# A change to a kernel

A Trainium2 kernel in raw Bass. Each change is traced through the code before it is run; then its result is given, and at the end why.

## The inputs

From the reference program:

~~~python
D_MODEL = 1024
BATCH = 1
SEQ = 512
DEPTH = 2
N_MIXERS = 3
ROPE_THETA = 500000.0
NORM_EPS = 1e-6
BLOCK = 128
NEG_INF = -1e30
SWA_HEADS = 16
SWA_KV_HEADS = 4
SWA_HEAD_DIM = D_MODEL // SWA_HEADS
SWA_GROUP = SWA_HEADS // SWA_KV_HEADS
SWA_WINDOW = 128
SWA_ROT = SWA_HEAD_DIM // 4
RWKV_HEAD_DIM = 64
RWKV_HEADS = D_MODEL // RWKV_HEAD_DIM
RWKV_DECAY_LORA = 64
RWKV_A_LORA = 64
RWKV_GATE_LORA = 160
RWKV_GN_EPS = 64e-5
MLA_HEADS = 16
MLA_NOPE = 64
MLA_ROPE = 32
MLA_V = 64
MLA_Q_LORA = 384
MLA_KV_LORA = 256
FFN_DIM = 2816
CONV_WIDTH = 3
F32 = jnp.float32
DEPTH_2 = 1
N_MEM = 256
A_HEADS = 4
A_HEAD_DIM = 64
A_V_DIM = 2 * A_HEAD_DIM
B_GROUPS = ((128, 1), (512, 4), (2048, 16))
B_HEADS_PER_GROUP = 4
B_HEAD_DIM = 128
C_HEADS = 4
C_HEAD_DIM = 128
N_BRANCHES = 3
BRANCH_WIDTH = 512
D_FF = -(-8 * D_MODEL // (3 * 256)) * 256
Q_BLOCK = 128
EPS = 1e-6
ALIBI_MAX_BIAS = 8.0
A_QK_COLS = A_HEADS * 2 * A_HEAD_DIM
A_V_COLS = A_HEADS * A_V_DIM
D_IN = sum(IN_SIZES)
def setup_inputs(seed=0):
    out = dict(first_inputs(seed))
    for name, value in second_inputs(seed + 1).items():
        if name != "x":
            out[name + "_2"] = value
    return out
def setup_inputs(seed=0):
    import zlib
    import numpy as np
    out = dict(_drawn_inputs(seed))
    spreads = {}
    factors = {'swa_q_gain': 6.419,
     'swa_k_gain': 5.587,
     'swa_sinks': 8.0,
     'rwkv_w1': 4.434,
     'rwkv_w2': 4.402,
     'rwkv_lnx_b': 7.229,
     'norm_mix_2': 4.928,
     'b_gate_2': 8.0,
     'a_q_norm_2': 8.0,
     'a_k_norm_2': 8.0,
     'a_lambda_q2_2': 44.368,
     'a_lambda_k2_2': 200.0,
     'a_subln_2': 29.43,
     'b_q_norm_2': 8.0,
     'b_k_norm_2': 8.0,
     'mem_norm_2': 8.0,
     'c_q_norm_2': 8.0,
     'c_k_norm_2': 8.0,
     'norm_ffn_2': 5.373}
    for name, (base, spread) in spreads.items():
        noise = np.random.default_rng([zlib.crc32(name.encode()), seed]).standard_normal(out[name].shape)
        drawn = base * np.exp(spread * noise) if base else spread * noise
        out[name] = __import__('jax').numpy.asarray(drawn.astype(out[name].dtype))
    for name, factor in factors.items():
        out[name] = (out[name] * factor).astype(out[name].dtype)
    return out
~~~

## The kernel

This version passes the check below. Parts that the changes do not touch are left out, as marked.

~~~python
import math
from contextlib import ExitStack
import numpy as np
import concourse.bass as bass
from concourse import mybir
F32 = mybir.dt.float32
F32R = mybir.dt.float32r
ALU = mybir.AluOpType
ACT = mybir.ActivationFunctionType
AX = mybir.AxisListType
P = 128
T = 512
D = 1024
KT = D // P
TT = T // P
FFN = 2816
FT = FFN // P
N_MEM = 256
# ... lines 19 to 23 left out
C = 64
# ... lines 25 to 78 left out
    before, upto = [], []
# ... lines 80 to 83 left out
    after = [np.where(half_ == q, i > t, i < t) for q in range(2)]
# ... lines 85 to 103 left out
CONST_SIZE = [sum(CONST_W[n] for n in s) for s in CONST_SETS]
# ... lines 105 to 110 left out
    def inc(self, ins, name):
        assert self.names[self.n % len(self.names)] == name, (name, self.names[self.n % len(self.names)])
        ins.then_inc(self.sem, 1)
        self.n += 1
    def wait(self, eng, j, name):
        eng.wait_ge(self.sem, j * len(self.names) + self.index[name] + 1)
# ... lines 117 to 119 left out
def build(nc, ctx, x_in, mem_in, w_in, vec_in, row_in, const_in, small_in, x_spill, out):
# ... lines 121 to 134 left out
    def at(off, *dims):
        n = int(np.prod(dims))
        assert off + n <= TOTAL, off + n
        v = arena[:, off:off + n]
        if len(dims) == 1:
            return v
        if len(dims) == 2:
            return v.rearrange("p (a b) -> p a b", a=dims[0])
        return v.rearrange("p (a b c) -> p a b c", a=dims[0], b=dims[1])
# ... lines 144 to 166 left out
        off = 0
# ... lines 168 to 172 left out
    def kview(buf, which, name):
        o, w = const(which, name)
        return buf[:, o:o + w]
    ident, ones, blk = (kview(kc, 0, n) for n in ("ident", "ones", "blk"))
# ... lines 177 to 179 left out
    banks = ctx.enter_context(nc.psum_tensor("banks", [P, 8 * 512], F32))
# ... lines 181 to 192 left out
    off = 0
# ... lines 194 to 197 left out
        for _, n in cut(kts):
# ... lines 199 to 216 left out
    def split_high(act, w):
# ... lines 218 to 223 left out
        act.activation(wsplit[w % SPLITS][0][:, 0:n], ring[w % RING][:, 0:n], ACT.Copy).then_inc(w_high, 1)
# ... lines 225 to 236 left out
    def unit_list():
        out_ = []
        def add(ph, **k):
# ... lines 240 to 266 left out
    NBUF = 8
# ... lines 268 to 270 left out
    M = Mem()
    M.nsq = at(NORM, 2, 512)
    M.nacc, M.nrs = at(NORM + 1024, 512), at(NORM + 1536, 512)
    o = BASE + 2 * KT * T
    M.score = at(o, NBUF, 512); o += NBUF * 512
    M.pts = at(o, 2, 512); o += 1024
    M.sq = at(o, 2, 512); o += 1024
    M.rs = at(o, 2, 512); o += 1024
    M.stmp = at(o, 2, 512); o += 1024
    M.qn = at(o, 2, 512); o += 1024
    M.t1 = at(o, 2, 512); o += 1024
    M.q = at(o, KT, T); o += KT * T
    M.k = at(o, 4, T); o += 4 * T
    M.v = at(o, TT, 256); o += TT * 256
    M.o = at(o, TT, D); o += TT * D
    kp_swa = at(o, CONST_SIZE[1]); o += CONST_SIZE[1]
    assert o <= NORM, o
    F = Mem()
    o = BASE + 2 * KT * T
    F.hid = pair(o, FT, T); o += 2 * FT * T
    F.sg = at(o, 2, 512); o += 1024
    F.stmp = at(o, 2, 512); o += 1024
    assert o <= NORM, o
    F.acc = at(NORM, 4, 512)
# ... lines 295 to 379 left out
    OUT_BANK = {"swa_o": 2, "a_o": 5, "b_o": 2, "c_o": 2}
# ... lines 381 to 400 left out
    def act_split(act, name, i, src, dst):
# ... lines 402 to 404 left out
        act.activation(dst[0], src((s0 + i) % 2), ACT.Copy).then_inc(act_high, 1)
    def dve_split(dve, name, i, src, dst):
        s0 = SG[name][0]
        dve.wait_ge(act_high, s0 + i + 1)
        dve.tensor_tensor(dst[1], src((s0 + i) % 2), dst[0].bitcast(F32), ALU.subtract).then_inc(act_low, 1)
# ... lines 410 to 422 left out
    R = Mem()
    R.k = at(XAT, KT, T)
    R.h = at(o, KT, T); R.xx = at(o + KT * T, KT, T)
    o += 2 * KT * T
    R.r = at(o, KT, T); o += KT * T
    R.v = at(o, TT, D); o += TT * D
    R.w1h = at(o, T); o += T
    R.a1h = at(o, T); o += T
    R.g1h = at(o, 2, T); o += 2 * T
    R.xv = [pair(o, KT, T), pair(o + 2 * KT * T, KT, T)]
    o += 4 * KT * T
    R.stmp = at(o, 2, T); o += 2 * T
    R.vt = at(o, T); o += T
    assert o <= TOTAL, o
    o = BASE
    R.w2 = [at(o + 2 * P * i, 2, P) for i in range(2)]
    o += 4 * P
    kp_rw = at(o, CONST_SIZE[2]); o += CONST_SIZE[2]
# ... lines 441 to 443 left out
    o = BASE + 4 * KT * T + 4 * T
    CORE = o
    R.AR, R.BK = [], []
    for i in range(2):
        R.AR.append([at(o + 1024 * d, NC, 2, C) for d in range(2)]); o += 2048
# ... lines 449 to 457 stand in the diff
    R.X = at(o, 2, C); o += P
    R.SA = at(o, 2, C); o += P
    R.S = at(o, 2, C); o += P
    R.SF = at(o, 2, C); o += P
    R.bp, R.zt = at(o, T), at(o + T, T); o += 2 * T
    R.F = [at(o + 16 * i, 2, NC) for i in range(2)]; o += 32
    R.E, R.cc, R.dd = at(o, 2, NC), at(o + 16, 2, NC), at(o + 32, 2, NC); o += 48
    R.bon = [at(o + 8 * i, 8) for i in range(2)]; o += 16
    R.m8, R.v8 = at(o, 8), at(o + 8, 8); o += 16
    assert o <= TOTAL, o
    R.g2 = at(CORE, 2, D)
    R.z = pair(CORE + 2 * D, KT, T)
    R.ztmp = at(CORE + 2 * D + 2 * KT * T, 2, T)
# ... lines 471 to 475 left out
    VARIANTS = [("rw_v", 3), ("rw_w1", 1), ("rw_r", 0), ("rw_a1", 4), ("rw_k", 2), ("rw_g1", 5)]
    N_KP = 2
    PRE_PE = ["ss", "sw0", "sa0", "sw1", "sa1"]
    PRE_ACT = ["ksq", "rn", "sw0", "sa0", "sw1", "sa1", "er0", "ea0", "ei0", "er1", "ea1", "ei1", "F"]
    PRE_DVE = ["mx", "kkn", "G0", "G1", "AR0", "AR1"]
# ... lines 481 to 493 stand in the diff
                 ("bonus_pe", BON_PE), ("bonus_dve", BON_DVE),
                 ("post_pe", POST_PE), ("post_act", POST_ACT), ("post_dve", POST_DVE),
                 ("inv_pe", INV_PE), ("inv_act", INV_ACT), ("inv_dve", INV_DVE), ("inv_pool", INV_POOL),
# ... lines 497 to 503 stand in the diff
        ch = c if d == 0 else TT - 1 - c
        return d, ch, 2 * ch + p
    w2_full = [sem(f"w2_full{i}") for i in range(2)]
    xx_ready = sem("xx_ready")
    def pe_rwkv(pe, tile, turn_values):
        for i, (name, _) in enumerate(VARIANTS):
            for k, t in enumerate(tiles_of[name]):
                def turn_last():
                    if name == "rw_v" and k:
                        turn_values("rw_v", k - 1, R.vt)
                    elif i == 1:
# ... lines 515 to 518 left out
        rp, ra, rd, rg, bp, bd, op, oa, od, p2, a2, d2, g2, pc, ac, dc, gc = steps()
        def ss(j, bank):
            ra.wait(pe, j, "ksq")
            rp.inc(pe.matmul(bank, blk, rn, start=True, stop=True), "ss")
        def lora(j, n, bank):
            d = int(n[2])
            src, i = (R.w1h, 0) if n[:2] == "sw" else (R.a1h, 1)
            pe.wait_ge(w2_full[j % 2], 16 * (j // 2 + 1))
            rp.inc(pe.matmul(bank, R.w2[j % 2][hf(d), i, :], src[hf(d), :], start=True, stop=True), n)
        def bonus(j, bank):
            bd.wait(pe, j, "rkk")
            for t in range(TT):
                mm = pe.matmul(bank[:, 2 * t:2 * t + 2], bprod[:, t * P:(t + 1) * P], half, start=True, stop=True)
            bp.inc(mm, "sum")
        def turn_y(j, n, bank):
            od.wait(pe, j, "bp" if n == "bt" else "yn")
            for t in range(TT):
                src = R.bp[:, t * P:(t + 1) * P] if n == "bt" else R.Y[j % 2][0][:, t, :, :].rearrange("p a b -> p (a b)")
                mm = pe.transpose(bank[:, t * P:(t + 1) * P], src, ident)
            op.inc(mm, n)
        def aux(i, q):
            j, slot = i // TT, 2 * (i % TT) + q
            bank = PP[1]
            if slot == 0 and j + 1 < KT:
                ss(j + 1, bank)
            elif 1 <= slot <= 4 and j + 1 < KT:
                lora(j + 1, PRE_PE[slot], bank)
            elif slot == 5:
                bonus(j, bank)
            elif slot >= 6 and j:
                turn_y(j - 1, POST_PE[slot - 6], bank)
        def aux_left(i, q):
# ... lines 551 to 555 left out
            elif slot == 5:
                bd.wait(pe, j, "bon")
            elif slot == 6 and j:
                oa.wait(pe, j - 1, "zt")
            elif slot == 7 and j:
                od.wait(pe, j - 1, "z")
        def scores(i):
            j, c = i // TT, i % TT
            AR, BK = R.AR[j % 2], R.BK[j % 2]
            if c == 0:
# ... lines 566 to 581 stand in the diff
                        d, ch, n = lane(c, q, p)
                        for h in range(2):
# ... lines 584 to 659 stand in the diff
                                   start=True, stop=True)
            pc.inc(mm, "SA")
            for h in range(2):
# ... lines 663 to 680 stand in the diff
                                   start=False, stop=True)
                if last and h == 0:
                    pc.inc(mm, "S")
            pc.inc(mm, "Y")
        eye = kview(kp_rw, 2, "eye64")
        ss(0, psum[0])
        for b, n in enumerate(PRE_PE[1:]):
            lora(0, n, psum[1 + b])
        for i in range(ITERS + 1):
            off, seq = i < ITERS, i > 0
            if off:
                scores(i)
# ... lines 693 to 734 stand in the diff
        pe.wait_ge(kp_full, 16 * N_KP)
        for j in range(KT):
            if j >= 2:
                pe.wait_ge(z_ready, j - 1)
            pe.matmul(psum[2 + j % 2][:, :], R.g2[:, 0, j * P:(j + 1) * P], R.g1h[:, 0, :], start=True, stop=False)
            pe.matmul(psum[2 + j % 2][:, :], R.g2[0:32, 1, j * P:(j + 1) * P], R.g1h[0:32, 1, :], start=False, stop=True) \
              .then_inc(sem("g_done"), 1)
    def act_rwkv(act, link, copy_tiles):
# ... lines 743 to 752 left out
        for i, (name, _) in enumerate(VARIANTS):
# ... lines 754 to 764 left out
        rp, ra, rd, rg, bp, bd, op, oa, od, p2, a2, d2, g2, pc, ac, dc, gc = steps()
        def ksq(j):
            if j:
                rd.wait(act, j - 1, "AR1")
            ra.inc(act.activation(rn, R.k[:, j, :], ACT.Square, scale=vcol("k_k", j)), "ksq")
# ... lines 770 to 782 left out
        def factor(j, n):
            if n == "F":
                ra.inc(act.activation(R.F[j % 2], R.E, ACT.Exp, bias=ZB, scale=-KAPPA), n)
                return
            d = int(n[2])
            inc, exc = G[d], sw[d]
            s = -KAPPA if d == 0 else KAPPA
            rd.wait(act, j, f"G{d}")
            if n[:2] == "er":
                i = act.activation(er[d], inc if d == 0 else exc, ACT.Exp, bias=ZB, scale=s)
            elif n[:2] == "ea":
                i = act.activation(ea[d], exc if d == 0 else inc, ACT.Exp, bias=ZB, scale=s)
            else:
                i = act.activation(ei[d], inc if d == 0 else exc, ACT.Exp, bias=ZB, scale=-s)
            ra.inc(i, n)
# ... lines 798 to 801 left out
        def shifted_bonus(j, bank):
# ... lines 803 to 805 left out
            oa.inc(act.activation(R.zt, bank, ACT.Identity, bias=vcol("lnx_b", j)), "zt")
        ksq(0)
        act.preload_act_table_set("natural_log_exp_and_others")
        norm_k(0)
        for b, n in enumerate(PRE_PE[1:]):
            sigmoid(0, n, psum[1 + b])
        for n in PRE_ACT[6:]:
            factor(0, n)
        for i in range(ITERS + 1):
# ... lines 815 to 826 stand in the diff
                for p in range(2):
# ... lines 828 to 883 stand in the diff
                outputs(1)
        rstd(KT - 1)
        shifted_bonus(KT - 1, psum[2])
        barrier(act, "gate")
        for j in range(KT):
            act_split(act, "z", j, lambda p: R.ztmp[:, p, :], R.z[j])
    def pool_rwkv(pool, advance):
# ... lines 891 to 900 left out
        for name, _ in VARIANTS:
# ... lines 902 to 908 left out
        pool.dma_start(kp_rw, const_in[:, sum(CONST_SIZE[:2]):sum(CONST_SIZE[:3])]).then_inc(kp_full, 16)
        pool.wait_ge(kp_full, 16)
        barrier(pool, "core")
        rp, ra, rd, rg, bp, bd, op, oa, od, p2, a2, d2, g2, pc, ac, dc, gc = steps()
        eye = kview(kp_rw, 2, "eye64")
# ... lines 914 to 930 left out
        def keep_state(it, q):
            j, c, st = it // TT, it % TT, 2 * it + q
            if st:
                dc.wait(pool, st - 1, "S")
            else:
                rd.wait(pool, 0, "mx")
            if c == 0 and q == 0:
                ra.wait(pool, j, "F")
# ... lines 939 to 946 left out
        for i in range(ITERS + 1):
            off, seq = i < ITERS, i > 0
            j, c = i // TT, i % TT
            more = j + 1 < KT
            if seq:
                keep_state(i - 1, 0)
            if off:
# ... lines 954 to 963 stand in the diff
                    k_a(j + 1, 0)
                if c == 2 and more:
                    k_a(j + 1, 1)
                if c == 3 and more:
                    b_k(j + 1, 0)
            if seq:
                keep_state(i - 1, 1)
            if off and c == 3 and more:
                b_k(j + 1, 1)
        barrier(pool, "gate")
        pool.dma_start(R.g2, small_in[:, 2 * D:4 * D].rearrange("p (a b) -> p a b", a=2)).then_inc(kp_full, 16)
    def dve_rwkv(dve, link, move_values):
# ... lines 976 to 984 left out
        for i, (name, mu) in enumerate(VARIANTS):
            for kt in range(KT):
# ... lines 987 to 992 left out
                dve.scalar_tensor_tensor(R.stmp[:, (SG["xv"][0] + n_) % 2, :], R.xx[:, kt, :], vcol("mu", 8 * mu + kt), h[:, kt, :],
                                         ALU.mult, ALU.add).then_inc(xv_ready, 1)
# ... lines 995 to 1001 left out
        barrier(dve, "core")
        rp, ra, rd, rg, bp, bd, op, oa, od, p2, a2, d2, g2, pc, ac, dc, gc = steps()
        lanes = kview(kp_rw, 2, "lane_mask").rearrange("p (q b) -> p q b", q=2)
        diag = kview(kp_rw, 2, "diag").rearrange("p (q b) -> p q b", q=2)
# ... lines 1006 to 1011 stand in the diff
            rp.wait(dve, j, "ss")
            rd.inc(dve.tensor_scalar(rn, bank, 1e-24, None, ALU.max), "mx")
        def kk(j):
            ra.wait(dve, j, "rn")
# ... lines 1016 to 1018 left out
        def decay_sums(j, d):
            ra.wait(dve, j, f"sw{d}")
            rd.wait(dve, j, "kkn")
            if j:
                rg.wait(dve, j - 1, "BK1")
                ra.wait(dve, j - 1, "F")
# ... lines 1025 to 1054 left out
        def y_mean(j):
            ac.wait(dve, 2 * (TT * j + TT - 1) + 1, "Y")
# ... lines 1057 to 1086 left out
        def spread(i, slot):
            j, c = i // TT, i % TT
            more, prev = j + 1 < KT, j > 0
# ... lines 1090 to 1131 left out
            elif at_ == (3, "U3") and prev:
                y_normed(j - 1)
            elif at_ == (3, "U4") and more:
                a_(j + 1, 1)
            elif at_ == (3, "U5") and prev:
                y_out(j - 1, PP[1])
            elif at_ == (3, "U6") and more:
                r_(j + 1, 1)
        for i in range(ITERS + 1):
# ... lines 1141 to 1155 stand in the diff
                gc.wait(dve, st, "SF")
                if c_ == TT - 1 and q == 1:
                    dc.inc(dve.memset(R.S, 0.0), "S")
                    return
                pc.wait(dve, st, "S")
                for d in range(2):
                    n = lane(c_, q, d ^ q)[2]
                    s_ = dve.scalar_tensor_tensor(R.S[:, d, :], PP[d][:, P:P + C], R.F[it // TT % 2][:, d, n:n + 1], R.SF[:, d, :],
                                                  ALU.mult, ALU.add)
# ... lines 1165 to 1201 stand in the diff
        y_average(KT - 1)
        y_centre(KT - 1)
        y_square(KT - 1)
        y_var(KT - 1)
        y_normed(KT - 1)
# ... lines 1207 to 1218 left out
    def _(sp):
# ... lines 1220 to 1233 left out
    def _(pe):
        def tile(t, rhs, gate=None, mid=None):
            wait_bank(pe, t)
            for p, (b0, n) in zip(pieces_of[t], cut(kts_of[t])):
                pe.wait_ge(w_low, p + 1)
                hi, lo = wsplit[p % SPLITS]
                for b in range(n):
# ... lines 1241 to 1248 left out
                    mm = pe.matmul(dst, lo[:, c], x[0], start=False, stop=kt == kts_of[t] - 1)
                    if b == n - 1:
                        mm.then_inc(piece_done, 1)
# ... lines 1252 to 1269 left out
        def turn_values(name, f, src):
# ... lines 1271 to 1277 left out
            for q in range(src.shape[-1] // P):
                mm = pe.transpose(psum[6 + v % 2][:, q * P:(q + 1) * P], src[:, q * P:(q + 1) * P], ident)
            mm.then_inc(v_turned, 1)
        def project(names, rhs, gate=None):
            seq = [(name, f, t, N_MEM if name in ("c_k", "c_v") else T) for name in names
                   for f, t in enumerate(tiles_of[name])]
            def small(i):
                if 1 <= i <= len(seq):
                    name, f, _, width = seq[i - 1]
# ... lines 1287 to 1301 left out
        def attend(ph):
            us = units[ph]
            L = LAG[ph]
            A = att(ph)
            def scores(U):
# ... lines 1307 to 1311 left out
                if ph == "swa":
                    a = 64 * (h % 2)
                    lhs, rhs = M.q[a:a + 64, h // 2, qs], M.k[a:a + 64, h // 4, ks]
                elif ph == "a":
                    lhs, rhs = B.aq[64 * c:64 * c + 64, h, qs], B.ak[64 * c:64 * c + 64, h, ks]
                elif ph == "c":
                    lhs, rhs = B.cq[:, h, qs], B.ck[:, h, ks]
                else:
                    lhs, rhs = B.bq[:, g, qs], B.bk[:, g, ks]
                pe.matmul(psum[2 + u % 3][:, 0:U["n"] * P], lhs, rhs, start=True, stop=True).then_inc(AT_S, 1)
            def turn(U):
# ... lines 1323 to 1326 left out
                for b in range(U["n"]):
                    mm = pe.transpose(psum[5 + u % 2][:, b * P:(b + 1) * P], A.score[:, u % NBUF, b * P:(b + 1) * P], ident)
                mm.then_inc(AT_PT, 1)
            def pv(U):
# ... lines 1331 to 1334 left out
                for b in range(U["n"]):
# ... lines 1336 to 1344 left out
                    mm = pe.matmul(psum[7][:, 0:v.shape[-1]], A.pts[:, u % 2, b * P:(b + 1) * P], v,
                                   start=U["first"] and b == 0, stop=U["last"] and b == U["n"] - 1)
                mm.then_inc(AT_V, 1)
            last = {"swa": "swa_k", "a": "a_k", "c": "c_q"}.get(ph, f"b_k{ph[-1]}")
            pe.wait_ge(HN_OUT if ph == "swa" else HN_Q, hn[last] + len(tiles_of[last]))
# ... lines 1350 to 1359 left out
        def turn_out(name, src, n, after=None):
            for f in range(n):
# ... lines 1362 to 1366 left out
                for q in range(TT):
                    mm = pe.transpose(psum[OUT_BANK[name] + f % 2][:, q * P:(q + 1) * P], src(f, q), ident)
                mm.then_inc(turned, 1)
# ... lines 1370 to 1373 left out
        def ffn(L):
            name = ("ch0", "ch1", "ffn")[L]
            fm(f"up{L}", h_split, gate=lambda kt: wait_split(pe, name, kt))
            fm(f"down{L}", lambda kt: F.hid[kt], gate=lambda kt: wait_split(pe, f"hid{L}", kt))
# ... lines 1378 to 1425 left out
    def _(act):
# ... lines 1427 to 1430 left out
        def hn_tiles(name, n, group, width=T, src=None):
            h0 = hn[name]
            s = att(name)
            for i in range(n):
                H = h0 + i
                if src is None:
                    t = tiles_of[name][i]
                    wait_tile(act, t)
                    bank = bank_of(t)
                else:
                    bank = src(i)
                if H >= 2:
                    act.wait_ge(HN_ST, H - 1)
                act.activation(s.sq[:, H % 2, 0:width], bank[:, 0:width], ACT.Square).then_inc(HN_SQ, 1)
# ... lines 1445 to 1452 left out
        def copy_tiles(name, dst, func=ACT.Copy, only=None, buffers=2):
# ... lines 1454 to 1464 left out
        def square(name, j, src, width=T):
            n = NORMS.index(name)
            i = KT * n + j
            if n and name != "mem":
                act.wait_ge(x_ready, NXB[name] + j + 1)
            if i >= 2:
                act.wait_ge(N_ACC, i - 1)
            act.activation(M.nsq[:, i % 2, 0:width], src[:, j, :], ACT.Square).then_inc(N_SQ, 1)
# ... lines 1473 to 1492 left out
        def attend(ph):
            us = units[ph]
            L = LAG[ph]
# ... lines 1496 to 1529 left out
        def ffn(L):
            if L < 2:
                for n, t in enumerate(tiles_of[f"up{L}"]):
# ... lines 1533 to 1542 left out
                    if g:
# ... lines 1544 to 1547 left out
                        act.activation(F.sg[:, m % 2, :], F.acc[:, (44 * L + 2 * i) % 4, :], ACT.Silu).then_inc(sem("silu"), 1)
                        if i:
                            act_split(act, f"hid{L}", i - 1, lambda p: F.stmp[:, p, :], F.hid[i - 1])
            else:
                for n, t in enumerate(tiles_of["up2"]):
                    i = n // 2
                    advance(t)
                    if n % 2 == 0:
# ... lines 1556 to 1558 left out
                        act.activation(F.sg[:, i % 2, :], bank_of(t)[:, :], ACT.Silu).then_inc(glu_gate, 1)
# ... lines 1560 to 1593 left out
        def values(name, width=T):
            h = {"b_v1": "b0", "b_v2": "b1", "b_v3": "b2", "c_v": "b3"}.get(name)
            if h:
                act.wait_ge(AT_V, units[h][-1]["u"] + 1)
            copy_tiles(name, lambda k: (B.pts[:, (VT[name][0] + k) % 2, 0:width], P))
# ... lines 1599 to 1651 left out
    def _(pool):
        link = linker(pool, pool_chain)
        def add_square(name, j, width=T):
# ... lines 1655 to 1663 left out
            else:
                pool.wait_ge(N_ACC, i)
                pool.tensor_tensor(a, a, s, ALU.add).then_inc(N_ACC, 1)
# ... lines 1667 to 1727 left out
    def _(dve):
        link = linker(dve, dve_chain)
        def norm(name, src=xT, dst=None, tmp=None, width=T):
# ... lines 1731 to 1743 left out
        def hn_tiles(name, n, gain, dst, rope=False, width=T, src=None, after=None):
            h0 = hn[name]
            s = att(name)
            def rotate(i):
# ... lines 1748 to 1754 left out
                dve.tensor_tensor(d, d, tw, ALU.add).then_inc(HN_OUT, 1)
# ... lines 1756 to 1772 left out
        def move_values(name, dst, only=None):
# ... lines 1774 to 1783 left out
        def add_x(name):
            for k, t in enumerate(tiles_of[name]):
                wait_tile(dve, t)
                dve.tensor_tensor(xT[:, k, :], bank_of(t)[:, :], xT[:, k, :], ALU.add).then_inc(x_ready, 1)
        def attend(ph):
            us = units[ph]
            L = LAG[ph]
# ... lines 1791 to 1793 left out
            for s in range(len(us) + L + 2):
                r = s - L - 2
                if 0 <= r < len(us) and us[r]["last"]:
# ... lines 1797 to 1805 left out
                    elif ph == "a":
# ... lines 1807 to 1809 left out
                        else:
                            link(dve.tensor_tensor(ri, ri, lam, ALU.mult))
                            dve.wait_ge(AT_D, U["G"])
                            dve.scalar_tensor_tensor(B.O4[:, qb, h * P:(h + 1) * P], psum[7][:, 0:P], ri, B.tA,
                                                     ALU.mult, ALU.add).then_inc(AT_D, 1)
# ... lines 1815 to 1822 left out
                if s < len(us):
# ... lines 1824 to 1828 left out
                    if ph == "c":
                        dve.tensor_reduce(mx, bank, AX.X, ALU.max).then_inc(AT_M, 1)
                    else:
# ... lines 1832 to 1839 left out
                        dve.tensor_tensor_reduce(out=A.score[:, u % NBUF, 0:w], in0=bank, in1=bias, scale=1.0,
                                                 scalar=3 * NEG, op0=ALU.add, op1=ALU.max, accum_out=mx).then_inc(AT_M, 1)
                    if U["last"]:
# ... lines 1843 to 1848 left out
                        else:
                            a = (u - 2) % 12
                            dve.tensor_reduce(nm, mxc[:, a:a + 3], AX.X, ALU.max, negate=True).then_inc(AT_N, 1)
        def ffn(L):
# ... lines 1853 to 1855 left out
            for i in range(FT):
                tmp = F.stmp[:, (SG[f"hid{L}"][0] + i) % 2, :]
                dve_free(dve, f"hid{L}", i)
                if L < 2:
                    for g in range(2):
# ... lines 1861 to 1865 left out
                        dve.scalar_tensor_tensor(a[:, 0:T - 1], b[:, 1:T], vcol("conv_w", L * 132 + 88 + g * FT + i),
                                                 a[:, 0:T - 1], ALU.mult, ALU.add).then_inc(conv_done, 1)
# ... lines 1868 to 1987 left out
    both = lambda n: np.concatenate([a[n][0][0], a[n][0][1]], axis=1)
# ... lines 1989 to 2018 left out
    col = lambda v: np.asarray(v).reshape(-1, P).T
    two = lambda v: np.concatenate([v, v])[:, None]
# ... lines 2021 to 2055 left out
~~~

## The check

Each version is built for the chip and then run in the instruction-level simulator with its race detector on. The run must end, and the outputs must be finite and agree with the reference within bounds. A version can fail by a data race, a semaphore race, a deadlock, NaN or inf, wrong values, a read of memory that it has not written, or a refusal by the build. The simulator fills memory that was never written with NaN and refuses most reads of bytes that still belong to an earlier tile. The race detector takes semaphore waits and drains, with what follows from them, as order. Queue order serves between TensorE's matmuls and transposes, except in the row-tile case below; on another engine it does not order a compute instruction's write after an earlier compute instruction's read, whatever the distance. It also counts as data races, when nothing orders them, two engines on one PSUM bank and 32-partition quadrant, reads included; two matmuls from different row tiles of one tiling mode into one bank and quadrant; and two Pool instructions in which different Q7 cores both read or both write the same 16 partitions, the cores being counted from each operand's start partition. A wait on an engine's compute instruction covers its earlier compute instructions. Most reads of SBUF or PSUM bytes last written under another tensor's name are refused, padding included.

## Change 1, to the kernel above

~~~diff
--- before.py
+++ after.py
@@ -449,9 +449,11 @@
         R.BK.append([[at(o + 1024 * d + 512 * i_, T) for i_ in range(2)] for d in range(2)]); o += 2048
     R.Y = [[at(o + 1024 * i + 512 * d, TT, 2, C) for d in range(2)] for i in range(2)]; o += 2048
     R.AM = [at(o + 768 * i, 2, 2, 3 * C) for i in range(2)]; o += 2 * 768
-    R.TK = [at(o + 768 * i, 2, 384) for i in range(2)]; o += 2 * 768
+    R.TK = [at(o + 512 * i, 2, 256) for i in range(2)]; o += 1024
     R.U = [at(o + 256 * i, 2, 2, C) for i in range(2)]; o += 512
     R.D = at(o, 2, 2, C); o += 256
+    R.DF = at(o, 2, C); o += P
+    R.E2, R.E4 = at(o, 2, C), at(o + P, 2, C); o += 2 * P
     R.NM = at(o, 2, 3, P); o += 768
     R.P2 = at(o, 2, 2, P); o += 512
     R.P4 = at(o, 2, 2, P); o += 512
@@ -481,13 +483,11 @@
     PRE_POOL = ["kd0", "kd1", "BK0", "BK1", "kds"]
     BON_PE, BON_DVE = ["sum"], ["rkk", "bon"]
     POST_PE, POST_ACT, POST_DVE = ["bt", "yt"], ["rstd", "zt"], ["bp", "ysum", "var", "yn", "z"]
-    two = lambda *s: [f"{n}_{h}" for n in s for h in range(2)]
-    INV_PE = ["NT", "A"] + two("S1") + ["S2_0", "U2_0", "S2_1", "U2_1", "S3_0", "U3_0", "S3_1", "U3_1"] + \
-        two("T", "U4", "Q1", "U5", "Q2", "U6")
-    INV_ACT = two("S1", "S2", "S3", "T", "Q1", "Q2")
-    INV_DVE = two("DT", "D", "M", "U2", "U3", "U4", "U5", "U6")
-    INV_POOL = two("U1")
-    SEQ_PE, SEQ_ACT, SEQ_DVE, SEQ_POOL = ["R", "SA", "S", "Y"], ["SA", "Y"], ["X", "S"], ["SF"]
+    INV_PE = ["NT", "A", "S1", "S2", "U2", "S3", "U3", "T", "U4", "Q1", "U5", "Q2", "U6"]
+    INV_ACT = ["S1", "S2", "U2", "S3", "U3", "T", "U4", "Q1", "Q2"]
+    INV_DVE = ["NM", "DF", "D", "M", "S1", "S2", "U2", "S3", "U3", "U4", "Q1", "U5", "Q2", "U6"]
+    INV_POOL = ["U1", "E2", "E4"]
+    SEQ_PE, SEQ_ACT, SEQ_DVE, SEQ_POOL = ["R", "SA", "S", "Y"], ["X", "SA", "Y"], ["S"], ["SF"]
     def steps():
         return [Steps(sem("core_" + n), l) for n, l in
                 (("pre_pe", PRE_PE), ("pre_act", PRE_ACT), ("pre_dve", PRE_DVE), ("pre_pool", PRE_POOL),
@@ -497,7 +497,7 @@
                  ("seq_pe", SEQ_PE), ("seq_act", SEQ_ACT), ("seq_dve", SEQ_DVE), ("seq_pool", SEQ_POOL))]
     ITERS = KT * TT
     PI, PJ, PX, PP = psum[0:2], psum[2:4], psum[4:6], psum[6:8]
-    both_x = banks[:, 4 * 512:6 * 512].rearrange("p (h b) -> p h b", h=2)
+    both_i, both_j, both_x = (banks[:, 1024 * k:1024 * k + 1024].rearrange("p (h b) -> p h b", h=2) for k in range(3))
     hf = lambda i: slice(64 * i, 64 * i + 64)
     def lane(c, q, p):
         d = p ^ q
@@ -566,16 +566,22 @@
                 rd.wait(pe, j, "AR1")
                 rg.wait(pe, j, "BK1")
             if i:
-                a2.wait(pe, i - 1, "Q2_1")
+                a2.wait(pe, i - 1, "Q2")
+                d2.wait(pe, i - 1, "Q2")
             for q in range(2):
                 for p in range(2):
                     d, ch, n = lane(c, q, p)
                     for h in range(2):
                         mm = pe.matmul(PJ[h][hf(p), C * q:C * q + C], AR[d][hf(h), n, 0, :], BK[d][0][hf(h), C * n:C * n + C],
                                        start=True, stop=True)
+            for q in range(2):
+                for p in range(2):
+                    d, ch, n = lane(c, q, p)
+                    mm = pe.matmul(PJ[1][hf(1 - p), P + C * (1 - q):P + C * (2 - q)], BK[d][0][hf(1), C * n:C * n + C],
+                                   AR[d][hf(1), n, 0, :], start=True, stop=True)
             p2.inc(mm, "NT")
             if i:
-                d2.wait(pe, i - 1, "U6_1")
+                d2.wait(pe, i - 1, "U6")
             for k in range(2):
                 for q in range(2):
                     for p in range(2):
@@ -584,76 +590,95 @@
                             mm = pe.matmul(PI[h][hf(p), 256 * q + P * k:256 * q + P * k + P], BK[d][k][hf(h), C * n:C * n + C],
                                            AR[d][hf(h), n, :, :].rearrange("p a b -> p (a b)"), start=True, stop=True)
             p2.inc(mm, "A")
-        def product(bank, col, lhs, rhs):
+        def product(into, col, lhs, rhs):
             for q in range(2):
-                for p in range(2):
-                    mm = pe.matmul(bank[hf(p), col + C * q:col + C * q + C], lhs(hf(p), q), rhs(hf(p), q), start=True, stop=True)
+                for r in range(2):
+                    for h in range(2):
+                        mm = pe.matmul(into[h][hf(r ^ h), col + C * q:col + C * q + C], lhs(hf(r), h, q), rhs(hf(r), h, q),
+                                       start=True, stop=True)
             return mm
-        def half_of(buf, h, k):
-            return lambda r, q: buf[r, h, k, C * q:C * q + C]
-        def square(i, h, s):
+        def half_of(buf, k):
+            return lambda r, h, q: buf[r, h, k, C * q:C * q + C]
+        def square(i, s):
             if s == 1:
-                d2.wait(pe, i, f"D_{h}")
-                m, mt = (lambda r, q: R.D[r, h, q, :]), half_of(R.NM, h, 0)
+                d2.wait(pe, i, "D")
+                m, mt = (lambda r, h, q: R.D[r, h, q, :]), half_of(R.NM, 0)
             else:
-                a2.wait(pe, i, f"S{s - 1}_{h}")
+                a2.wait(pe, i, f"S{s - 1}")
+                d2.wait(pe, i, f"S{s - 1}")
                 src = R.P2 if s == 2 else R.P4
-                m, mt = half_of(src, h, 0), half_of(src, h, 1)
+                m, mt = half_of(src, 0), half_of(src, 1)
             if s < 3:
-                product(PJ[h], 0, mt, m)
-                mm = product(PJ[h], P, m, mt)
+                product(PJ, 0, mt, m)
+                mm = product(PJ, P, m, mt)
             else:
-                mm = product(PJ[h], 0, m, mt)
-            p2.inc(mm, f"S{s}_{h}")
-        def grow(i, h, s):
-            u = lambda r, q: R.U[i % 2][r, h, q, :]
+                mm = product(PJ, 0, m, mt)
+            p2.inc(mm, f"S{s}")
+        def grow(i, s):
+            u = lambda r, h, q: R.U[i % 2][r, h, q, :]
             if s == 2:
-                d2.wait(pe, i, f"M_{h}")
-                g2.wait(pe, i, f"U1_{h}")
-                lhs = half_of(R.P2, h, 1)
+                d2.wait(pe, i, "M")
+                g2.wait(pe, i, "U1")
+                g2.wait(pe, i, "E2")
+                lhs = lambda r, h, q: R.E2[r, q, :] if h else R.P2[r, 0, 1, C * q:C * q + C]
             elif s == 3:
-                d2.wait(pe, i, f"U2_{h}")
-                lhs = half_of(R.P4, h, 1)
+                d2.wait(pe, i, "U2")
+                a2.wait(pe, i, "U2")
+                g2.wait(pe, i, "E4")
+                lhs = lambda r, h, q: R.E4[r, q, :] if h else R.P4[r, 0, 1, C * q:C * q + C]
             elif s == 4:
-                d2.wait(pe, i, f"U3_{h}")
-                lhs = lambda r, q: R.D[r, h, q, :]
+                a2.wait(pe, i, "S3")
+                d2.wait(pe, i, "S3")
+                a2.wait(pe, i, "U3")
+                d2.wait(pe, i, "U3")
+                lhs = lambda r, h, q: R.D[r, h, q, :]
             else:
-                a2.wait(pe, i, f"Q{s - 4}_{h}")
-                lhs, u = half_of(R.P2, h, 1), half_of(R.P2, h, 0)
-            p2.inc(product(PI[h], 0, lhs, u), f"U{s}_{h}")
-        def merge(i, h, m):
-            u = lambda r, q: R.U[i % 2][r, h, q, :]
+                a2.wait(pe, i, f"Q{s - 4}")
+                d2.wait(pe, i, f"Q{s - 4}")
+                lhs, u = half_of(R.P2, 1), half_of(R.P2, 0)
+            p2.inc(product(PI, 0, lhs, u), f"U{s}")
+        def merge(i, m):
+            u = lambda r, h, q: R.U[i % 2][r, h, q, :]
             if m == 1:
-                a2.wait(pe, i, f"T_{h}")
-            d2.wait(pe, i, f"U{m + 3}_{h}")
-            product(PJ[h], 0, half_of(R.NM, h, m), u)
-            p2.inc(product(PJ[h], P, u, lambda r, q: eye[r, :]), f"Q{m}_{h}")
-        def tokens(i, h):
+                a2.wait(pe, i, "T")
+                a2.wait(pe, i, "U4")
+                d2.wait(pe, i, "U4")
+            else:
+                d2.wait(pe, i, "U5")
+            product(PJ, 0, half_of(R.NM, m), u)
+            p2.inc(product(PJ, P, u, lambda r, h, q: eye[r, :]), f"Q{m}")
+        def tokens(i):
             j, c = i // TT, i % TT
-            a2.wait(pe, i, f"S3_{h}")
-            ch = lane(c, 0, h)[1]
-            for k in range(2):
-                pe.transpose(PJ[h][:, P * k:P * k + P], R.BK[j % 2][h][k][:, ch * P:(ch + 1) * P], ident)
-            v = lambda r, q: R.v[r, lane(c, q, r.start // 64)[1], j * P + C * h:j * P + C * h + C]
-            p2.inc(product(PJ[h], 2 * P, lambda r, q: R.AM[i % 2][r, h, q, C:2 * C], v), f"T_{h}")
+            a2.wait(pe, i, "S3")
+            d2.wait(pe, i, "S3")
+            for d in range(2):
+                ch = lane(c, 0, d)[1]
+                for k in range(2):
+                    mm = pe.transpose(PJ[d][:, P * k:P * k + P], R.BK[j % 2][d][k][:, ch * P:(ch + 1) * P], ident)
+            p2.inc(mm, "T")
         def read_state(it, q):
             j, c, st = it // TT, it % TT, 2 * it + q
             if st:
+                ac.wait(pe, st - 1, "Y")
+            for h in range(2):
+                for p in range(2):
+                    pe.matmul(PX[h][hf(p), 0:C], R.AM[it % 2][hf(p), h, q, C:2 * C], values(it, c, q, p, h),
+                              start=True, stop=False)
+            if st:
                 dc.wait(pe, st - 1, "S")
-                ac.wait(pe, st - 1, "Y")
             for k in range(2):
                 for p in range(2):
                     d, ch, n = lane(c, q, p)
                     for h in range(2):
                         mm = pe.matmul(PX[h][hf(p), C * k:C * k + C], R.AR[j % 2][d][hf(h), n, k, :], R.S[hf(h), d, :],
-                                       start=True, stop=k == 0)
+                                       start=k == 1, stop=k == 0)
             pc.inc(mm, "R")
         def values(it, c, q, p, h):
             return R.v[hf(p), lane(c, q, p)[1], it // TT * P + C * h:it // TT * P + C * h + C]
         def solve(it, q):
             c, st = it % TT, 2 * it + q
-            d2.wait(pe, it, "U6_1")
-            dc.wait(pe, st, "X")
+            d2.wait(pe, it, "U6")
+            ac.wait(pe, st, "X")
             for h in range(2):
                 for p in range(2):
                     mm = pe.matmul(PP[0][hf(p), C * h:C * h + C], R.U[it % 2][hf(p), h, q, :], R.X[hf(p), h, :],
@@ -663,18 +688,20 @@
                 for p in range(2):
                     pe.matmul(PX[h][hf(p), C:2 * C], R.AM[it % 2][hf(p), h, q, 2 * C:3 * C], values(it, c, q, p, h),
                               start=False, stop=False)
-        def advance_state(it, q):
+        def push_state(it, q):
             c, st = it % TT, 2 * it + q
             ac.wait(pe, st, "SA")
-            last = c == TT - 1 and q == 1
-            for k in (() if last else (1, 0)):
+            if c == TT - 1 and q == 1:
+                return
+            for k in (1, 0):
                 for h in range(2):
                     for d in range(2):
                         g = d ^ q
                         mm = pe.matmul(PP[d][hf(h), P:P + C], R.TK[it % 2][hf(g), d, P * k + C * h:P * k + C * h + C],
                                        values(it, c, q, g, h) if k else R.SA[hf(g), h, :], start=k == 1, stop=k == 0)
-            if not last:
-                pc.inc(mm, "S")
+            pc.inc(mm, "S")
+        def outputs(it, q):
+            last = it % TT == TT - 1 and q == 1
             for h in range(2):
                 for p in range(2):
                     mm = pe.matmul(PX[h][hf(p), C:2 * C], R.AM[it % 2][hf(p), h, q, 0:C], R.SA[hf(p), h, :],
@@ -693,42 +720,42 @@
             if seq:
                 read_state(i - 1, 0)
             if off:
-                aux(i, 0)
-                square(i, 0, 1)
-                square(i, 1, 1)
+                square(i, 1)
             if seq:
                 solve(i - 1, 0)
             if off:
-                for s in (2, 3):
-                    for h in range(2):
-                        square(i, h, s)
-                        grow(i, h, s)
+                aux(i, 0)
+                square(i, 2)
+                grow(i, 2)
                 aux_left(i, 0)
             if seq:
-                advance_state(i - 1, 0)
+                push_state(i - 1, 0)
             if off:
-                tokens(i, 0)
-                tokens(i, 1)
-                grow(i, 0, 4)
-                grow(i, 1, 4)
+                square(i, 3)
+                grow(i, 3)
+            if seq:
+                outputs(i - 1, 0)
+            if off:
+                tokens(i)
+                grow(i, 4)
             if seq:
                 read_state(i - 1, 1)
             if off:
                 aux(i, 1)
-                for h in range(2):
-                    merge(i, h, 1)
-                for h in range(2):
-                    grow(i, h, 5)
+                merge(i, 1)
             if seq:
                 solve(i - 1, 1)
             if off:
-                for h in range(2):
-                    merge(i, h, 2)
-                for h in range(2):
-                    grow(i, h, 6)
+                grow(i, 5)
                 aux_left(i, 1)
             if seq:
-                advance_state(i - 1, 1)
+                push_state(i - 1, 1)
+            if off:
+                merge(i, 2)
+            if seq:
+                outputs(i - 1, 1)
+            if off:
+                grow(i, 6)
         turn_y(KT - 1, "bt", psum[2])
         turn_y(KT - 1, "yt", psum[3])
         barrier(pe, "gate")
@@ -815,12 +842,16 @@
             off, seq = i < ITERS, i > 0
             j, c = i // TT, i % TT
             more = j + 1 < KT
-            def ev(name, h, dst, n):
-                p2.wait(act, i, f"{name}_{h}")
-                a2.inc(act.activation(dst, PJ[h][:, 0:n], ACT.Copy), f"{name}_{h}")
+            flat = lambda v: v.rearrange("p a b -> p (a b)")
+            def ev(name, src, dst):
+                p2.wait(act, i, name)
+                a2.inc(act.activation(dst, src, ACT.Copy), name)
+            def rhs(q):
+                pc.wait(act, 2 * (i - 1) + q, "R")
+                ac.inc(act.activation(R.X, both_x[:, :, 0:C], ACT.Copy), "X")
             def solved(q):
                 pc.wait(act, 2 * (i - 1) + q, "SA")
-                ac.inc(act.activation(R.SA.rearrange("p a b -> p (a b)"), PP[0][:, 0:P], ACT.Copy), "SA")
+                ac.inc(act.activation(flat(R.SA), PP[0][:, 0:P], ACT.Copy), "SA")
             def outputs(q):
                 it = i - 1
                 pc.wait(act, 2 * it + q, "Y")
@@ -828,56 +859,58 @@
                     d, ch, n = lane(it % TT, q, p)
                     o_ = act.activation(R.Y[it // TT % 2][d][hf(p), ch, :, :], both_x[hf(p), :, C:2 * C], ACT.Copy)
                 ac.inc(o_, "Y")
-            flat = lambda v: v.rearrange("p a b -> p (a b)")
+            if off and c == 0 and more:
+                ksq(j + 1)
+            if seq:
+                rhs(0)
             if off:
-                if c == 0 and more:
-                    ksq(j + 1)
-                for h in range(2):
-                    ev("S1", h, flat(R.P2[:, h, :, :]), 256)
+                ev("S1", PJ[0][:, 0:256], flat(R.P2[:, 0, :, :]))
+            if seq:
+                solved(0)
+            if off:
                 if c == 1 and more:
                     sigmoid(j + 1, "sa0", PP[1])
                 if c == 2 and more:
                     sigmoid(j + 1, "sa1", PP[1])
                 if c == 3 and j:
                     shifted_bonus(j - 1, PP[1])
-            if seq:
-                solved(0)
-            if off:
-                for h in range(2):
-                    ev("S2", h, flat(R.P4[:, h, :, :]), 256)
+                ev("S2", PJ[0][:, 0:256], flat(R.P4[:, 0, :, :]))
+                ev("U2", PI[1][:, 0:P], flat(R.U[i % 2][:, 1, :, :]))
                 if c == 3 and more:
                     factor(j + 1, "er1")
-                for h in range(2):
-                    ev("S3", h, flat(R.D[:, h, :, :]), P)
+                ev("S3", PJ[0][:, 0:P], flat(R.D[:, 0, :, :]))
+                ev("U3", PI[1][:, 0:P], flat(R.U[i % 2][:, 1, :, :]))
                 if c == 0 and more:
                     norm_k(j + 1)
                 if c == 2 and more:
                     factor(j + 1, "er0")
+            if seq:
+                outputs(0)
+            if off:
+                ev("T", both_j[:, :, 0:256], R.TK[i % 2])
+                ev("U4", PI[1][:, 0:P], flat(R.U[i % 2][:, 1, :, :]))
+                if c == 2 and more:
+                    factor(j + 1, "ea0")
                 if c == 3 and more:
                     factor(j + 1, "ea1")
             if seq:
-                outputs(0)
+                rhs(1)
             if off:
-                for h in range(2):
-                    ev("T", h, R.TK[i % 2][:, h, :], 384)
-                if c == 2 and more:
-                    factor(j + 1, "ea0")
                 if c == 3 and more:
                     factor(j + 1, "ei1")
-                    factor(j + 1, "F")
-                for h in range(2):
-                    ev("Q1", h, flat(R.P2[:, h, :, :]), 256)
                 if c == 0 and more:
                     sigmoid(j + 1, "sw0", PP[1])
                 if c == 1 and more:
                     sigmoid(j + 1, "sw1", PP[1])
+                ev("Q1", PJ[0][:, 0:256], flat(R.P2[:, 0, :, :]))
             if seq:
                 solved(1)
             if off:
                 if c == 2 and more:
                     factor(j + 1, "ei0")
-                for h in range(2):
-                    ev("Q2", h, flat(R.P2[:, h, :, :]), 256)
+                if c == 3 and more:
+                    factor(j + 1, "F")
+                ev("Q2", PJ[0][:, 0:256], flat(R.P2[:, 0, :, :]))
                 if c == 2 and j:
                     rstd(j - 1)
             if seq:
@@ -954,10 +987,15 @@
                 if c == 0 and j + 2 < KT:
                     rp.wait(pool, j, "sa1")
                     load_w2(j + 2)
-                for h in range(2):
-                    d2.wait(pool, i, f"D_{h}")
-                    g2.inc(pool.tensor_tensor(R.U[i % 2][:, h, :, :], R.D[:, h, :, :],
-                                              eye.unsqueeze(1).to_broadcast([P, 2, C]), ALU.add), f"U1_{h}")
+                d2.wait(pool, i, "D")
+                pool.tensor_tensor(R.U[i % 2][:, 0, :, :], R.D[:, 0, :, :], eye.unsqueeze(1).to_broadcast([P, 2, C]), ALU.add)
+                for q in range(2):
+                    u_ = pool.tensor_tensor(R.U[i % 2][:, 1, q, :], R.DF[:, 1 - q, :], eye, ALU.add)
+                g2.inc(u_, "U1")
+                for s, src, dst in ((1, R.P2, R.E2), (2, R.P4, R.E4)):
+                    d2.wait(pool, i, f"S{s}")
+                    g2.inc(pool.tensor_tensor(dst, src[:, 1, 1, :].rearrange("p (q b) -> p q b", q=2),
+                                              eye.unsqueeze(1).to_broadcast([P, 2, C]), ALU.add), f"E{2 * s}")
                 if c == 0:
                     k_sum(j)
                 if c == 1 and more:
@@ -1006,6 +1044,7 @@
         below = const(2, "diag_t")[0]
         below = kp_rw[:, below:below + 3 * P].rearrange("p (m b) -> p m b", m=3)
         reset = kview(kp_rw, 2, "reset")
+        eye = kview(kp_rw, 2, "eye64")
         c8 = lambda v: v.rearrange("p (c t) -> p c t", c=NC)
         flat = lambda v: v.rearrange("p a b -> p (a b)")
         def floor_k(j, bank):
@@ -1141,15 +1180,16 @@
             off, seq = i < ITERS, i > 0
             j, c = i // TT, i % TT
             more = j + 1 < KT
+            us = R.U[i % 2].rearrange("p h q b -> p h (q b)")
             def add_u(s):
-                for h in range(2):
-                    p2.wait(dve, i, f"U{s}_{h}")
-                    u = flat(R.U[i % 2][:, h, :, :])
-                    d2.inc(dve.tensor_tensor(u, PI[h][:, 0:P], u, ALU.add), f"U{s}_{h}")
-            def add_values(q):
-                it = i - 1
-                pc.wait(dve, 2 * it + q, "R")
-                dc.inc(dve.tensor_tensor(R.X, both_x[:, :, 0:C], R.TK[it % 2][:, :, 2 * P + C * q:2 * P + C * q + C], ALU.add), "X")
+                p2.wait(dve, i, f"U{s}")
+                d2.inc(dve.tensor_tensor(us[:, 0, :], PI[0][:, 0:P], us[:, 0, :], ALU.add), f"U{s}")
+            def add_both(s):
+                p2.wait(dve, i, f"U{s}")
+                d2.inc(dve.tensor_tensor(us, both_i[:, :, 0:P], us, ALU.add), f"U{s}")
+            def ev(name, dst):
+                p2.wait(dve, i, name)
+                d2.inc(dve.tensor_copy(dst, PJ[1][:, 0:256]), name)
             def new_state(q):
                 it = i - 1
                 st, c_ = 2 * it + q, it % TT
@@ -1165,37 +1205,37 @@
                 dc.inc(s_, "S")
             if off:
                 p2.wait(dve, i, "NT")
-                for h in range(2):
-                    d2.inc(dve.tensor_tensor(R.NM[:, h, :, :], PJ[h][:, 0:P].unsqueeze(1).to_broadcast([P, 3, P]), below, ALU.mult),
-                           f"DT_{h}")
+                d2.inc(dve.tensor_tensor(R.NM, both_j[:, :, 0:P].unsqueeze(2).to_broadcast([P, 2, 3, P]),
+                                         below.unsqueeze(1).to_broadcast([P, 2, 3, P]), ALU.mult), "NM")
+                d2.inc(dve.tensor_tensor(flat(R.DF), PJ[1][:, P:2 * P], flat(diag), ALU.mult), "DF")
                 p2.wait(dve, i, "A")
-                four = [PI[h].rearrange("p (q b) -> p q b", q=2) for h in range(2)]
-                for h in range(2):
-                    d2.inc(dve.tensor_tensor(R.D[:, h, :, :], four[h][:, :, 0:C], diag, ALU.mult), f"D_{h}")
-            if seq:
-                add_values(0)
-            if off:
-                for h in range(2):
-                    d2.inc(dve.tensor_tensor(R.AM[i % 2][:, h, :, :], four[h][:, :, C:4 * C], lanes, ALU.mult), f"M_{h}")
+                four = banks[:, 0:1024].rearrange("p (h q b) -> p h q b", h=2, q=2)
+                d2.inc(dve.tensor_tensor(R.D, four[:, :, :, 0:C], diag.unsqueeze(1).to_broadcast([P, 2, 2, C]), ALU.mult), "D")
+                d2.inc(dve.tensor_tensor(R.AM[i % 2], four[:, :, :, C:4 * C],
+                                         lanes.unsqueeze(1).to_broadcast([P, 2, 2, 3 * C]), ALU.mult), "M")
+                ev("S1", flat(R.P2[:, 1, :, :]))
                 spread(i, "M")
+                ev("S2", flat(R.P4[:, 1, :, :]))
                 add_u(2)
                 spread(i, "U2")
-                add_u(3)
             if seq:
                 new_state(0)
             if off:
+                p2.wait(dve, i, "S3")
+                d2.inc(dve.tensor_tensor(R.D[:, 1, :, :], PJ[1][:, 0:P].rearrange("p (q b) -> p q b", q=2),
+                                         eye.unsqueeze(1).to_broadcast([P, 2, C]), ALU.add), "S3")
+                add_u(3)
                 spread(i, "U3")
                 add_u(4)
                 spread(i, "U4")
-            if seq:
-                add_values(1)
-            if off:
-                add_u(5)
+                ev("Q1", flat(R.P2[:, 1, :, :]))
                 spread(i, "U5")
-                add_u(6)
+                add_both(5)
             if seq:
                 new_state(1)
             if off:
+                ev("Q2", flat(R.P2[:, 1, :, :]))
+                add_both(6)
                 spread(i, "U6")
         y_bonus(KT - 1)
         y_mean(KT - 1)
~~~

### Trace

1. The diff, hunk by hunk.
 - Arena: `R.TK` drops from 2x768 to 2x512 words; `R.DF` (128) and `R.E2`, `R.E4` (256) are added. Net -128 words.
 - Step lists: one name per step instead of per head; "X" moves from DVE to ACT.
 - Views `both_i`, `both_j` are added over banks 0-1 and 2-3.
 - `scores`: a second score of head 1 goes into PJ[1] columns 128-255; waits are renamed, and one on d2 "Q2" is added.
 - `product`, `square`, `grow`, `merge`: both heads in one call, with head 1 written to `hf(r ^ h)`.
 - `tokens`: the value product is dropped. `read_state`: the value product goes into PX ahead of the state reads.
 - `advance_state` splits into `push_state` and `outputs`; the PE, ACT and DVE loops are reordered, and Pool's gains E2 and E4.

2. Do the lists match the issue order?
 - PE issues NT, A, S1, S2, U2, S3, U3, T, U4, Q1, U5, Q2, U6, equal to `INV_PE`.
 - ACT issues S1, S2, U2, S3, U3, T, U4, Q1, Q2, equal to `INV_ACT`.
 - DVE issues NM, DF, D, M, S1, S2, U2, S3, U3, U4, Q1, U5, Q2, U6, equal to its list. Pool issues U1, E2, E4.
 - In the sequence, ACT gives X, SA, Y for each q, DVE gives S, and PE gives R, SA, S, Y.
 - For c=3, q=1, `push_state` returns early, but `outputs` keeps `if last and h == 0: pc.inc(mm, "S")`, so the count holds. The assert in `inc` is met.

3. Does the swapped half of head 1 stay consistent?
 - D and NM are unswapped. S1 goes to P2 swapped, S2 to P4 unswapped, S3 to D swapped.
 - The added score lands at half 1-p, block 1-q; its direction (1-p)^(1-q) equals p^q, so the diag mask fits if it goes by direction (its definition is left out).
 - `R.DF[:, 1 - q, :]` puts U1 swapped in block q. U2 uses E2 (swapped) and comes out unswapped; U3 uses E4 (unswapped) and comes out swapped; U4 uses the new D (swapped) and comes out unswapped.
 - Q1 goes to P2 swapped, U5 comes out unswapped, and `add_both` adds it to an unswapped U. Q2 and U6 repeat this.
 - The identity is folded into E2, E4 and D for head 1, so the ACT copy replaces the add. The algebra closes.

4. Are the new buffers ordered?
 - DF: DVE writes it and then increments "D"; Pool waits "D", which covers DF. DVE's next DF write follows p2 "NT" of the next iteration, and PE had by then waited g2 "U1". Closed.
 - E2 and E4: Pool waits d2 S1 and S2; PE waits g2 E2 and E4. P2[:,1] is rewritten at Q1, after PE's E2 wait. Closed.
 - U[:,1]: Pool, then PE U2, then ACT, in a chain; DVE's add at U5 follows merge 1, which waits a2 "U4". Closed.
 - TK[i%2] is rewritten two iterations later, behind p2 "T", which PE issues after the old `push_state`. Closed.

5. Do two engines share a bank?
 - ACT reads PJ[0] while DVE reads PJ[1]; ACT reads PI[1] while DVE reads PI[0]. At T, ACT reads both PJ banks, but `tokens` waits a2 and d2 "S3" first, and `merge` 1 waits a2 "T".
 - `both_i` is read by DVE at U5 only after merge 1 waited a2 "U4". The next A waits d2 "U6". PX is now read by ACT alone. No conflict here.

6. Could the new loops block each other? PE's `solve(i-1, 0)` needs ACT's `rhs(0)`, which needs only R, issued earlier. DVE's `new_state(0)` needs `push_state`, issued after U2; its preceding S2 and U2 need nothing later. ACT's `rhs(1)` follows U4, and PE issues `read_state(i-1, 1)` after U4. No cycle appears in the printed waits; the `aux_left` waits are partly left out.

7. Row tiles, first the products. `product` writes `into[0][hf(r)]` from row tile r and `into[1][hf(1-r)]` from row tile r, so each bank half has one row tile throughout S1 to Q2. NT wrote PJ[h] from row tile h, but S1 waits d2 "D". A wrote PI[h] from row tile h, but U2 waits d2 "M". The added score uses row half 1 in PJ[1], the same as that bank's NT. Each change of row tile is separated by a wait.

8. Row tiles in `read_state`. The new first group is `pe.matmul(PX[h][hf(p), 0:C], R.AM[it % 2][hf(p), h, q, C:2 * C], values(...), start=True, stop=False)`. Its contraction partitions are hf(p), so its row tile is p.
 - The second group is `pe.matmul(PX[h][hf(p), C * k:C * k + C], R.AR[j % 2][d][hf(h), n, k, :], R.S[hf(h), d, :], ...)`, with row tile h.
 - By hand at it=0, q=0, st=0: PX[0] is bank 4, PX[1] bank 5. For h=0, p=1 the value product writes bank 4, partitions 64-127, columns 0-63 from row tile 64. Then k=0, p=1, h=0 accumulates into the same bytes from row tile 0. For h=1, p=0 the same happens in bank 5, partitions 0-63: row tile 0, then row tile 64.
 - Both are K=64, M=64 matmuls, thus one tiling mode.

9. Does a wait lie between the two groups? At st=0 `if st:` skips both waits, so nothing lies between. At st=1 `dc.wait(pe, st - 1, "S")` lies between, but that increment is DVE's `new_state`, which depends on pc "S" of step 0, issued before the value product. It says nothing about the value product's completion, and neither does the earlier `ac.wait(pe, st - 1, "Y")`. At the last step, st=63, it is the same.

10. Might PE queue order serve? The Trainium skill's PSUM page says different row tiles cannot access the same bank at the same time and that software must synchronize them; it measured error 1004 for such writes at four or more columns, and these write 64. The check likewise exempts row tiles from queue order.
 - The removed code kept them apart: the value product was formed in PJ by `tokens` and added by DVE. The later value product in `solve` comes behind `ac.wait(pe, st, "X")`, whose producer waits for R. Only the new pair has no such wait.

11. The accumulation flags themselves: k=0 adds with start False after the value product's start; k=1 starts columns 64-127 after k=0 is done and clears only bits. Values would be right if the matmuls ran in order.

12. Weighing: lists, parity, new buffers and bank sharing hold on the printed lines. The cross-row-tile pair in `read_state` is unordered on every step, first at iteration i=1, and is met before any output. The forecast is a data race on PX; the remaining doubt is whether the detector accepts an accumulating pair so close in the queue.

Verdict before the run: it fails with a data race (chance of passing: 15 in 100).

### Result

The version failed with a data race.

~~~text
PsumBankConflict: PSUM bank conflict (core 0): PE WRITE(banks) and the earlier PE WRITE(banks) both use PSUM bank 5, partitions 0-31, and nothing orders them: the earlier instruction is PE instruction #3449 and engine PE is only synchronized with PE instructions through #3418. PSUM collision: two Tensor Engine matmuls from different row tiles (stationary operands at SBUF partitions 0 and 64, tiling mode 64x64) write the same PSUM bank quadrant (partitions 0-63 and 0-63) without ordering. The PE array runs different row tiles of one tiling mode concurrently; on trn2 this is NRT error 1004 (PSUM_COLLISION) at 4 or more fp32 columns per matmul and silently wrong sums at 1-2 columns.
Prior Instruction I-5174 :  PE Matmult out=[dt.float32@banks_set+2560:[[4096, 64], [1, 64]]] in=[dt.float32@arena_49_set+29152:[[53168, 64], [1, 64]], dt.float32@arena_49_set+45920:[[53168, 64], [1, 64]]] start_tensor_calc=True stop_tensor_calc=False tile_size=(64, 64) tile_position=(0, 0) 
Current Instruction I-5177 :  PE Matmult out=[dt.float32@banks_set+2560:[[4096, 64], [1, 64]]] in=[dt.float32@arena_49_set+3453984:[[53168, 64], [1, 64]], dt.float32@arena_49_set+3437984:[[53168, 64], [1, 64]]] start_tensor_calc=False stop_tensor_calc=True tile_size=(64, 64) tile_position=(64, 0) 
~~~

## Trying a fix

Steps 8 and 9 found it: I-5174 is the value product in bank 5, row tile 0; I-5177 the state product, row tile 64. The repair tried here is a completion wait between them. Separately, the last `memset` of `R.S` lost the cover that "X" on DVE gave it.

~~~diff
--- before.py
+++ after.py
@@ -488,5 +488,5 @@
     INV_DVE = ["NM", "DF", "D", "M", "S1", "S2", "U2", "S3", "U3", "U4", "Q1", "U5", "Q2", "U6"]
     INV_POOL = ["U1", "E2", "E4"]
-    SEQ_PE, SEQ_ACT, SEQ_DVE, SEQ_POOL = ["R", "SA", "S", "Y"], ["X", "SA", "Y"], ["S"], ["SF"]
+    SEQ_PE, SEQ_ACT, SEQ_DVE, SEQ_POOL = ["V", "R", "SA", "S", "Y"], ["X", "SA", "Y"], ["S"], ["SF"]
     def steps():
         return [Steps(sem("core_" + n), l) for n, l in
@@ -663,8 +663,10 @@
             for h in range(2):
                 for p in range(2):
-                    pe.matmul(PX[h][hf(p), 0:C], R.AM[it % 2][hf(p), h, q, C:2 * C], values(it, c, q, p, h),
-                              start=True, stop=False)
+                    mm = pe.matmul(PX[h][hf(p), 0:C], R.AM[it % 2][hf(p), h, q, C:2 * C], values(it, c, q, p, h),
+                                   start=True, stop=False)
+            pc.inc(mm, "V")
             if st:
                 dc.wait(pe, st - 1, "S")
+            pc.wait(pe, st, "V")
             for k in range(2):
                 for p in range(2):
@@ -1196,4 +1198,5 @@
                 gc.wait(dve, st, "SF")
                 if c_ == TT - 1 and q == 1:
+                    pc.wait(dve, st, "R")
                     dc.inc(dve.memset(R.S, 0.0), "S")
                     return
~~~

The wait on "V" covers all four value products before any state product, at st=0 too. `Steps` shifts the other indices, and each step still issues V, R, SA, S, Y. The wait on "R" orders the final `memset` behind PE's read of `R.S`, and R never needs that `memset`. The risk is a second fault in the reordered loops, above all `aux_left(i, 1)` against left-out `spread` slots. A pass is more likely than not. Chance of passing: 77 in 100.

The patched version passed the check.

The pass confirms that the completion wait on "V" orders the two row tiles; the patched version was not run on a chip. The patch cures the fault and keeps the value product in the PX group. The "R" wait before `memset` was not tested alone, and whether the left-out Pool lines already ordered it stays open.

## Why change 1 failed

The check states that queue order does not serve across row tiles, and the Trainium skill's PSUM page says software must separate them. Before the change the value product was made in PJ, evacuated, and added by DVE's `add_values`, so in `read_state` each bank of PX was written from one row tile only, the state read's `hf(h)`. A chip would likely be harmed: the page measured error 1004 at four or more columns, and these matmuls write 64.

The trace in hindsight. The forecast was right. Steps 8 and 9 decided it: they name bank 5, "row tile 0, then row tile 64", and the missing wait. Step 7 is false where it says "each bank half has one row tile throughout S1 to Q2": `tokens` transposes against the full `ident` in between, over all 128 rows, guarded by the "S3" and "T" waits. The result settles step 12's doubt about an accumulating pair close in the queue. Step 3 relied on the left-out diag mask, and step 6 on left-out `aux_left` lines. Missed: dropping `add_values(1)` took its `pc.wait` on "R" away from DVE, so at i=32 the printed lines show only the "SF" wait before `dve.memset(R.S, 0.0)` while PE may still read `R.S`. The patched version adds the wait on "R" there. The first run, which lacked it, stopped at the PX fault, and Pool lines are left out.

To carry over. When a product is moved into a PSUM accumulation group, compare its operand start partitions with those of every other matmul that writes the same bank and quadrant, other columns and other groups included: if the row tiles of one tiling mode differ, look for a wait that covers the earlier matmul's completion.
